# A change to a kernel

A Trainium2 kernel in raw Bass. Each change is traced through the code before it is run; then its result is given, and at the end why.

## The inputs

From the reference program:

~~~python
D_MODEL = 1024
BATCH = 1
SEQ = 512
DEPTH = 2
PLE_DIM = 256
N_A = DEPTH // 2
N_B = DEPTH - N_A
SB_HEAD_DIM = 64
SB_HEADS = D_MODEL // SB_HEAD_DIM
SB_WIDTH = SB_HEADS * SB_HEAD_DIM
DIFF_QK_DIM = 64
DIFF_V_DIM = 2 * DIFF_QK_DIM
DIFF_HEADS = D_MODEL // DIFF_V_DIM
DIFF_QK_WIDTH = DIFF_HEADS * DIFF_QK_DIM
DIFF_WIDTH = DIFF_HEADS * DIFF_V_DIM
N_BUCKETS = 32
MAX_DISTANCE = 128
BLOCK_Q = 128
EPS = 1e-6
NEG_INF = -1e30
kernel_name = "yoco_stickbreak_diffattn_hybrid"
_drawn_inputs = setup_inputs
def setup_inputs(seed: int = 0) -> dict:
    key = jax.random.key(seed)
    ks = jax.random.split(key, 18)
    def nrm(k, shape, scale):
        return jax.random.normal(k, shape, jnp.float32) * scale
    def gain(k, shape):
        return 1.0 + 0.02 * jax.random.normal(k, shape, jnp.float32)
    fan = D_MODEL ** -0.5
    return {
        "x": nrm(ks[0], (BATCH, SEQ, D_MODEL), 1.0),
        "p": nrm(ks[1], (DEPTH, BATCH, SEQ, PLE_DIM), 1.0),
        "attn_norm": gain(ks[2], (DEPTH, D_MODEL)),
        "w_in_a": nrm(ks[3], (N_A, D_MODEL, 4 * SB_WIDTH), fan),
        "w_out_a": nrm(ks[4], (N_A, SB_WIDTH, D_MODEL), SB_WIDTH ** -0.5),
        "kv_norm": gain(ks[5], (D_MODEL,)),
        "w_kv": nrm(ks[6], (D_MODEL, 2 * DIFF_QK_WIDTH + DIFF_WIDTH), fan),
        "w_q_b": nrm(ks[7], (N_B, D_MODEL, 2 * DIFF_QK_WIDTH + DIFF_WIDTH), fan),
        "diff_lambda": nrm(ks[8], (N_B, 4, DIFF_QK_DIM), 0.1),
        "diff_subln": gain(ks[9], (N_B, DIFF_V_DIM)),
        "w_out_b": nrm(ks[10], (N_B, DIFF_WIDTH, D_MODEL), DIFF_WIDTH ** -0.5),
        "rel_bias": nrm(ks[11], (N_BUCKETS, DIFF_HEADS), 0.5),
        "ple_norm": gain(ks[12], (DEPTH, D_MODEL)),
        "w_ple_proj": nrm(ks[13], (DEPTH, PLE_DIM, D_MODEL), PLE_DIM ** -0.5),
        "w_ple_gate": nrm(ks[14], (DEPTH, D_MODEL, D_MODEL), fan),
        "final_norm": gain(ks[15], (D_MODEL,)),
    }
def setup_inputs(seed=0):
    import zlib
    import numpy as np
    out = dict(_drawn_inputs(seed))
    spreads = {}
    factors = {'attn_norm': 3.943,
     'kv_norm': 6.016,
     'diff_subln': 25.184,
     'ple_norm': 41.932,
     'final_norm': 8.164}
    for name, (base, spread) in spreads.items():
        noise = np.random.default_rng([zlib.crc32(name.encode()), seed]).standard_normal(out[name].shape)
        drawn = base * np.exp(spread * noise) if base else spread * noise
        out[name] = __import__('jax').numpy.asarray(drawn.astype(out[name].dtype))
    for name, factor in factors.items():
        out[name] = (out[name] * factor).astype(out[name].dtype)
    return out
~~~

## The kernel

This version passes the check below. Parts that the changes do not touch are left out, as marked.

~~~python
from contextlib import ExitStack
import math
import numpy as np
import concourse.bass as bass
from concourse import mybir
F32 = mybir.dt.float32
F32R = mybir.dt.float32r
ALU = mybir.AluOpType
ACT = mybir.ActivationFunctionType
AX = mybir.AxisListType
D = 1024
S = 512
NT = D // 128
DP = 256
HEADS_A = 16
HEADS_B = 8
# ... lines 17 to 21 left out
U_G, U_V, U_Q, U_O, U_P, U_T, U_LAYER = 0, 8, 16, 32, 40, 44, 52
R_G, R_Q, R_O, R_P, R_T, R_LAYER = 0, 8, 24, 32, 40, 48
UNITS = 2 * U_LAYER
BW = 640
GROUPS = [[(3, 0), (2, 128)], [(1, 0)], [(0, 0)]]
GCOLS = [384, 384, 512]
NGA = 3 * HEADS_A
NSB = 4 * HEADS_B
Q_TILES = [0, 5, 10, 16, 21, 26, 30, 32, 32]
Q_READ, Q_HI, Q_LO, Q_WEIGHTS = (2, 3, 5, 6.25), (2.5, 3.5, 5.5, 6.5), (3, 4, 6, 7), (0, 1, 4, 7)
G_BANKS = [2, 3, 4, 5]
V_BANKS = [[6, 7, 0, 1], [2, 3, 6, 7]]
O_BANKS = [0, 1, 2, 3]
P_BANKS = [6, 7, 0, 1]
# ... lines 36 to 41 stand in the diff
            return where.enter_context(nc.sbuf_tensor(name, shape, dt))
        def sem(name):
            return ctx.enter_context(nc.semaphore(name))
        bank = [ctx.enter_context(nc.psum_tensor(f"bank{i}", [128, 512], F32)) for i in range(8)]
        h = sb("h", [128, NT * S])
        ph = [sb(f"split{i}_hi", [128, NT * S], F32R) for i in range(2)]
        pl = [sb(f"split{i}_lo", [128, NT * S], F32R) for i in range(2)]
        gp = sb("gp", [128, NT * S])
        wf = sb("w_f32", [128, 2, UNIT])
# ... lines 51 to 63 left out
        lam = sb("lam", [128, 4])
        tb = sb("table_sb", [NB + 1, HEADS_B])
        small = sb("small", [128, 16])
        tA, tB = ExitStack(), ExitStack()
        with tA:
            vph = sb("v_cols_hi", [128, 2, 4, 128], F32R, tA)
            vpl = sb("v_cols_lo", [128, 2, 4, 128], F32R, tA)
            neg1 = sb("neg1", [128, 128], F32R, tA)
# ... lines 72 to 81 stand in the diff
        with tB:
            e1 = sb("e1", [128, 4, S], F32, tB)
            e2 = sb("e2", [128, 2, S], F32, tB)
            bt = sb("bias_tile", [128, 2, S], F32, tB)
# ... lines 86 to 92 stand in the diff
        toh = e1_flat[0:NB + 1, BW:2 * BW]
        brow = [e1_flat[:, 2 * BW:3 * BW], e2_flat[:, 0:BW]]
        s_x = [sem(f"s_x{i}") for i in range(4)]
        s_cst = sem("s_cst")
# ... lines 97 to 105 left out
        s_unit = sem("s_unit")
        s_ple = sem("s_ple")
        s_read = sem("s_read")
# ... lines 109 to 122 left out
        s_z = sem("s_z")
        s_abs = sem("s_abs")
        s_ex = sem("s_ex")
        s_ln = sem("s_ln")
# ... lines 127 to 132 stand in the diff
        s_pl = sem("s_pl")
        s_av = sem("s_av")
        s_vp = sem("s_vp")
        s_og = sem("s_og")
# ... lines 137 to 144 left out
        s_p = sem("s_p")
        s_pfh = sem("s_pfh")
# ... lines 147 to 173 left out
        def X(which, k, part=slice(0, S)):
            return which[:, k * S + part.start:k * S + part.stop]
        def tile(buf, k):
            return buf[:, k * S:(k + 1) * S] if isinstance(k, int) else buf[:, bass.ds(k * S, S)]
# ... lines 178 to 210 left out
        def _(pe):
# ... lines 212 to 223 left out
            def unit(u, slot, which, r, ready=None):
                open_unit(u, slot, r)
                for k in range(NT):
                    if ready is not None:
                        pe.wait_ge(ready[0], ready[1] + k + 1)
                    last = product(slot, which, k, k == 0, k == NT - 1)
                last.then_inc(s_unit, 1)
            def stat(v):
                pe.wait_ge(s_ss, 9 * (v + 1))
                last = pe.matmul(bank[6][:, :], lhsT=ones[:, :], rhs=ssq[:, :], start=True, stop=True)
                for i in range(4) if v in (0, 2) else ():
                    last = pe.matmul(bank[7][:, i:i + 1], lhsT=ssq[:, 128 * i:128 * i + 128],
# ... lines 236 to 246 left out
            def values(L):
                for half in range(2):
                    if half == 1:
                        pe.wait_ge(s_read, L * R_LAYER + R_G + NT)
                    for j in range(4):
                        u = L * U_LAYER + U_V + 4 * half + j
                        pe.wait_ge(s_wl, u + 1)
                        for i in range(4):
# ... lines 255 to 257 left out
                            for kk in range(2):
                                k = 2 * j + kk
                                c = slice(512 * kk, 512 * kk + 512)
                                last = mm3(bank[V_BANKS[half][i]][:, :], X(ph[0], k, rows), X(pl[0], k, rows),
                                           wh[:, j, c], wl[:, j, c], k == 0, k == NT - 1)
                            if j == 3 and i < 3:
                                last.then_inc(s_vres, 1)
                        last.then_inc(s_unit, 1)
# ... lines 266 to 268 left out
            def scores_a(a, am, P):
# ... lines 270 to 277 left out
                rows = slice(64 * hd, 64 * hd + 64)
                for n, (i, off) in enumerate(GROUPS[g]):
                    w = S - 128 * i
                    o = z[:, off:off + w]
                    kc, qc = slice(128 * i, 128 * i + 128), slice(128 * i, S)
                    last = mm3(o, kh[rows, par, kc], kl[rows, par, kc], qh[rows, par, qc], ql[rows, par, qc],
                               n == 0, True)
                n = len(GROUPS[g])
# ... lines 286 to 306 stand in the diff
                par = (am // 6) % 2
                o = bank[6 + hd]
                pe.wait_ge(s_pl, a + 1)
# ... lines 310 to 313 left out
                for i, off in GROUPS[g]:
                    w = S - 128 * i
                    last = mm3(o[:, 128 * i:S], vph[:, par, i, :], vpl[:, par, i, :],
                               awh[:, am % 2, off:off + w], awl[:, am % 2, off:off + w], i == 3, True)
                last.then_inc(s_av, 1)
            def block_a(P, Pm, dense, attend):
                a0 = P * 6 - 6 if isinstance(P, int) else P * 6 + (-6)
                u0 = P * 2 + U_Q
                for l in range(6):
                    am = (Pm * 6 + l - 6) % 12
                    a = a0 + l
                    first = isinstance(a, int) and a == 0
# ... lines 326 to 332 stand in the diff
                        if l % 2 == 0:
                            open_unit(u0 + c, slot, P * 2 + (R_Q + c))
                        for k in range(4 * (l % 2), 4 * (l % 2) + 4):
                            last = product(slot, 0, k, k == 0, k == NT - 1)
                        if l % 2:
                            last.then_inc(s_unit, 1)
                    if attend and first:
                        scores_a(a, am, P)
                    if not dense and l > 0:
                        out_early(0, l - 1, (0, 1))
                    if attend and not (isinstance(a, int) and a < 3):
                        heads_a(a - 3, (am - 3) % 12, P if l >= 3 else P - 1)
# ... lines 345 to 349 left out
            def out_early(L, k, units):
                for c in units:
                    if k == 0:
                        pe.wait_ge(s_wl, L * U_LAYER + U_O + c + 1)
                        if c < 2:
                            pe.wait_ge(s_read, L * R_LAYER + R_O + c - 1)
                        elif L == 0:
                            pe.wait_ge(s_we, NGA - 2)
                        else:
                            pe.wait_ge(s_ttr, 2 * NSB)
# ... lines 360 to 378 left out
            def transposes(a):
                hd, i = a // 4, 3 - a % 4
                pe.wait_ge(s_pr, a + 1)
                for j in (2, 3, 1, 0):
# ... lines 383 to 391 left out
                    last = pe.transpose(bank[b][:, c:c + 128], e1[:, a % 4, 128 * j:128 * j + 128], trif[:, :])
                last.then_inc(s_tr, 1)
            def head_b(hd):
                if hd > 0:
                    pe.wait_ge(s_on, hd)
                for j in (2, 3, 1, 0):
                    w = S - 128 * j
                    _, _, c, copy = PT[j]
                    pe.wait_ge(s_pte, 3 * hd + 1 + copy)
                    v = slice(UNIT * j + 128 * hd, UNIT * j + 128 * hd + 128)
                    last = mm3(bank[7][:, 128 * j:S], ph[1][:, v], pl[1][:, v],
                               pth[:, c:c + w], ptl[:, c:c + w], j == 2, True)
                last.then_inc(s_pv, 1)
            def head_stat(hd):
                pe.wait_ge(s_osq, hd + 1)
                if hd < HEADS_B - 1:
                    pe.wait_ge(s_pte, 3 * hd + 4)
                pe.matmul(bank[6][:, :], lhsT=ones[:, :], rhs=sq[:, :], start=True, stop=True).then_inc(s_nst, 1)
            def block_b(P):
                for l in range(8):
                    a = 8 * P + l - 8
                    if 0 < a < NSB:
                        scores_b(a, P)
                    if P == 4 and 1 <= l < 6:
                        out_early(1, l - 1, (0, 1))
                    if P < 4:
                        for m in range(Q_TILES[l], Q_TILES[l + 1]):
                            c, k = m // 8, m % 8
                            if k == 0:
                                open_unit(U_LAYER + U_Q + 4 * P + c, c, R_LAYER + R_Q + 4 * P + c)
                            last = product(c, 0, k, k == 0, k == NT - 1)
                            if k == NT - 1:
                                last.then_inc(s_unit, 1)
                    if a == 0:
                        scores_b(a, P)
                    tail_b(a)
            def tail_b(a):
                if a >= 6 and (a - 6) % 4 == 0 and (a - 6) // 4 < HEADS_B:
                    head_b((a - 6) // 4)
                if 2 <= a < NSB + 2:
                    transposes(a - 2)
                if a >= 8 and a % 4 == 0:
                    head_stat((a - 8) // 4)
            def gate_project(L):
                v = 2 * L
                for k, c in [(0, 0), (1, 0), (0, 1), (1, 1)] + [(k, c) for k in range(2, NT) for c in range(2)]:
                    if k == 0:
                        pe.wait_ge(s_wl, L * U_LAYER + U_G + c + 1)
                    pe.wait_ge(s_xl, 8 * v + k + 1)
                    last = product(c, 0, k, k == 0, k == NT - 1, G_BANKS[c])
                    if k == NT - 1:
                        last.then_inc(s_unit, 1)
                for n in range(2, NT):
                    if n == (4, 2)[L]:
                        stat(v)
                    pe.wait_ge(s_wl, L * U_LAYER + U_G + n + 1)
                    if n >= 4:
                        pe.wait_ge(s_read, L * R_LAYER + R_G + n - 3)
                    for k in range(NT):
                        last = product(n % 4, 0, k, k == 0, k == NT - 1, G_BANKS[n % 4])
                    last.then_inc(s_unit, 1)
            def rest(L):
                base = L * U_LAYER
                for k, n in ((6, 0), (6, 1), (6, 2), (7, 0), (6, 3), (7, 1), (7, 2), (7, 3)):
                    pe.wait_ge(s_ol, NT * L + k + 1)
                    last = product(n, 0, k, False, k == NT - 1, O_BANKS[n])
                    if k == NT - 1:
                        last.then_inc(s_unit, 1)
                for n in range(4, NT):
                    pe.wait_ge(s_wl, base + U_O + n + 1)
                    pe.wait_ge(s_read, L * R_LAYER + R_O + n - 3)
                    for k in range(NT):
                        last = product(n % 4, 0, k, k == 0, k == NT - 1, O_BANKS[n % 4])
                    last.then_inc(s_unit, 1)
                pe.wait_ge(s_pfl, L + 1)
                fh, fl = psplit[L]
                for n in range(4):
                    pe.wait_ge(s_wl, base + U_P + n + 1)
                    for nn in range(2):
                        r = 2 * n + nn
                        if r >= 2:
                            pe.wait_ge(s_read, L * R_LAYER + R_P + r - (5 if r < 4 else 3))
                        for kk in range(2):
                            c = slice(128 * (2 * nn + kk), 128 * (2 * nn + kk) + 128)
                            last = mm3(bank[P_BANKS[r % 4]][:, :], wh[:, n, c], wl[:, n, c], fh[:, kk, :], fl[:, kk, :],
                                       kk == 0, kk == 1)
                        last.then_inc(s_ple if nn == 0 else s_unit, 1)
                pe.wait_ge(s_read, L * R_LAYER + R_P + 6)
# ... lines 480 to 485 left out
            block_a(1, 1, True, True)
            with pe.Fori(1, 4) as it:
                block_a(it * 2, 0, True, True)
                block_a(it * 2 + 1, 1, True, True)
            block_a(8, 0, False, True)
            for a in range(NGA, NGA + 3):
                for k in range(2 * (a - NGA), 2 * (a - NGA) + 2):
                    out_early(0, k, (2, 3))
# ... lines 494 to 500 stand in the diff
            values(1)
            pe.wait_ge(s_idn, 2)
            for P in range(5):
                block_b(P)
            for a in range(NSB, NSB + 5):
                for k in ((0, 1), (), (2, 3), (4,), (5,))[a - NSB]:
                    out_early(1, k, (2, 3))
                if a == NSB + 1:
                    out_early(1, 5, (0, 1))
                tail_b(a)
            rest(1)
            stat(4)
        @block.scalar
        def _(act):
            def split_hi(u, slot, gain):
                if gain:
                    act.wait_ge(s_wg, u + (1 - U_LAYER))
                elif isinstance(u, int):
                    act.wait_ge(s_wd[slot % 2], 16 * (u // 2) + 16)
                act.wait_ge(s_unit, u - 3) if not isinstance(u, int) or u > 3 else None
                act.activation(wh[:, slot, :], wf[:, slot % 2, :], ACT.Copy).then_inc(s_wh, 1)
            def split_hi_loop(it, c, step, slot):
                act.wait_ge(s_wd[slot % 2], it * (8 * step) + (16 * (c // 2) + 16))
                act.wait_ge(s_unit, it * step + (c - 3))
                act.activation(wh[:, slot, :], wf[:, slot % 2, :], ACT.Copy).then_inc(s_wh, 1)
            def square(v, k, src):
                act.wait_ge(s_ss, k + (9 * v + 1))
                act.activation(sq[:, :], src, ACT.Square).then_inc(s_sq, 1)
            def norm(v):
                act.preload_act_table_set("natural_log_exp_and_others")
                act.wait_ge(s_stat, v + 1)
                act.activation(rms[:, :], bank[6][:, :], ACT.Ln, scale=1.0 / D, bias=EPS).then_inc(s_lnr, 1)
                if v in (0, 2):
                    act.activation(rmc[:, :], bank[7][:, 0:4], ACT.Ln, scale=1.0 / D, bias=EPS).then_inc(s_lnr, 1)
# ... lines 535 to 553 left out
            def values(L):
                act.wait_ge(s_rms, NORMED[2 * L])
                for half in range(2):
                    for j in range(4):
                        c = L * U_LAYER + U_V + j + 2
                        slot = (j + 2) % 4
                        if L == 1:
                            act.wait_ge(s_wg, half * 4 + (c + 1 - U_LAYER))
                            act.wait_ge(s_unit, half * 4 + (c - 3))
                            act.activation(wh[:, slot, :], wf[:, slot % 2, :], ACT.Copy).then_inc(s_wh, 1)
# ... lines 564 to 566 left out
                            act.activation(toh, oh, ACT.Copy, scale=tb[:, hd:hd + 1]).then_inc(s_toh, 1)
# ... lines 568 to 571 left out
                    for i in range(4):
                        if i < 3:
                            act.wait_ge(s_vres, half * 3 + (6 * L + i + 1))
                        else:
                            act.wait_ge(s_unit, half * 4 + (L * U_LAYER + U_V + 4))
# ... lines 577 to 579 left out
                if L == 1:
                    bias_out(HEADS_B - 1)
            def bias_out(hd):
                act.wait_ge(s_bst, 2 * hd + 2)
                act.dma_start(scratch[hd], brow[hd % 2]).then_inc(s_bout[hd % 2], 16)
            def stream_hi(v, k, scale):
                act.activation(tile(ph[v % 2], k), tile(h, k), ACT.Copy, scale=scale).then_inc(s_xh, 1)
            def slot_a(a, am, P, Pm, l, dense, attend):
                qh, ql, kh, kl = aqk
# ... lines 589 to 605 stand in the diff
                    w = GCOLS[b % 3]
                    act.wait_ge(s_tri, a - 1)
# ... lines 608 to 613 stand in the diff
                    if isinstance(P, int):
                        split_hi(2 * P + c, slot, False)
                    else:
                        it, b = P_it[0]
                        split_hi_loop(it, c + 2 * b, 4, slot)
                if attend and not last:
                    act.wait_ge(s_abs, a + 1)
                    act.activation(buf, buf, ACT.Exp, scale=-1.0).then_inc(s_ex, 1)
                if dense and l in (2, 4):
                    which = l // 2 - 1
                    act.wait_ge(s_read, P * 2 + (R_Q + which + 1))
                    if not (isinstance(P, int) and P < 2):
                        act.wait_ge(s_z, P * 6 - 6)
                    act.activation((qh, kh)[which][:, Pm, :], tmp[:, which, :], ACT.Copy,
                                   scale=(0.125, 1.0)[which]).then_inc(s_qh, 1)
                if attend and not last:
                    act.wait_ge(s_ex, a + 1)
                    act.activation(buf, buf, ACT.Ln, bias=1.0).then_inc(s_ln, 1)
            P_it = [None]
            def block_a(P, Pm, dense, attend):
                for l in range(6):
                    slot_a(P * 6 + (l - 6), (Pm * 6 + l - 6) % 12, P, Pm, l, dense, attend)
            def split_heads(L, p, done):
                act.wait_ge(s_unit, L * U_LAYER + U_O)
                act.wait_ge(s_og, done)
                act.activation(X(ph[0], p), tile(gp, p), ACT.Copy).then_inc(s_oh, 1)
            def out_project(L):
                v = 2 * L + 1
                def body(it):
                    for j in range(4):
                        k = it * 4 + j
                        u = L * U_LAYER + U_O + k + (4 if k < 2 else 2)
                        if k < 2 or k >= 4:
                            split_hi(u, u % 4, False)
                        act.wait_ge(s_read, it * 4 + (L * R_LAYER + R_O + j + 1))
                        stream_hi(v, k, gcol(3 + L, k))
                        square(v, k, tile(h, k))
                        if k == 3:
                            embed(L)
                for it in range(2):
# ... lines 654 to 660 stand in the diff
                    split_hi(u + 2, (u + 2) % 4, False)
                norm(2 * L + 1)
                act.preload_act_table(ACT.Sigmoid)
                v = 2 * L + 2
                for n in range(NT):
                    u = L * U_LAYER + U_T + n
                    act.wait_ge(s_read, L * R_LAYER + R_T + n + 1)
                    act.activation(tmp[:, n % 2, :], tmp[:, n % 2, :], ACT.Sigmoid).then_inc(s_sig, 1)
# ... lines 669 to 674 left out
                    if L == 1:
                        act.activation(tile(gp, n), tile(h, n), ACT.Copy, scale=gcol(5, n)).then_inc(s_hgain, 1)
                    if n == NT - 2 and u + 3 < UNITS:
                        split_hi(u + 3, (u + 3) % 4, gained(u + 3))
            def slot_b(a):
                if a % 4 == 0 and 0 <= a < NSB:
                    hd = a // 4 + 1
                    if 2 <= hd < HEADS_B:
                        act.wait_ge(s_ttr, 8 * (hd - 1))
                        load_bias(hd)
                if a >= 7 and (a - 7) % 4 == 0:
                    hd = (a - 7) // 4
                    act.wait_ge(s_pv, hd + 1)
                    if hd > 0:
                        act.wait_ge(s_nst, hd)
                    act.activation(sq[:, :], bank[7][:, :], ACT.Square).then_inc(s_osq, 1)
                if a >= 9 and a % 4 == 1:
                    hd = (a - 9) // 4
# ... lines 693 to 695 left out
                    act.activation(ssq[:, :], bank[6][:, :], ACT.Ln, scale=1.0 / 128, bias=EPS)\
# ... lines 697 to 707 left out
            def copies_b(a):
                for n in range(3):
                    hd, r = divmod(a - 3 - n, 4)
                    if r == 0 and 0 <= hd < HEADS_B:
# ... lines 712 to 715 left out
                        act.activation(pth[:, c:c + w], bank[b][:, 0:w], ACT.Copy).then_inc(s_pth, 1)
            def load_bias(hd):
                src = scratch[hd].rearrange("p n -> (p n)")[127:127 + 128 * (BW - 1)]
# ... lines 719 to 724 left out
            def dense_b(P, l):
                if P < 4:
                    if l in Q_HI:
                        c = Q_HI.index(l)
                        act.wait_ge(s_read, R_LAYER + R_Q + 4 * P + c + 1)
# ... lines 730 to 753 left out
            with act.Fori(1, 4) as it:
                P_it[0] = (it, 0)
                block_a(it * 2, 0, True, True)
                P_it[0] = (it, 1)
                block_a(it * 2 + 1, 1, True, True)
            for l in range(6):
                slot_a(42 + l, (42 + l) % 12, 8, 0, l, False, True)
                split_heads(0, l, 2 * l + 3)
# ... lines 762 to 772 stand in the diff
            out_project(0)
            embed_gate(0)
            gate_project(1)
# ... lines 776 to 778 left out
            for i in range(2):
                act.wait_ge(s_bout[i], 16 * (HEADS_B // 2))
            load_bias(0)
            load_bias(1)
            for P in range(5):
                for l in range(8):
# ... lines 785 to 790 left out
                    if P == 4 and l in (1, 3):
                        split_hi(U_LAYER + U_O + 2 + l // 2, 2 + l // 2, False)
# ... lines 793 to 795 left out
            for a in range(NSB, NSB + 6):
                slot_b(a)
                copies_b(a)
                if a == NSB + 3:
# ... lines 800 to 806 stand in the diff
        @block.vector
        def _(dve):
            def split_lo(u, slot):
                dve.wait_ge(s_wh, u + 1)
                dve.tensor_tensor(wl[:, slot, :], wf[:, slot % 2, :], wh[:, slot, :], ALU.subtract)\
# ... lines 812 to 816 left out
            def stream_lo(v, k, gain):
                src, out, hi = tile(h, k), tile(pl[v % 2], k), tile(ph[v % 2], k)
                dve.wait_ge(s_xh, k + (8 * v + 1))
                if gain is None:
                    dve.tensor_tensor(out, src, hi, ALU.subtract).then_inc(s_xl, 1)
                else:
                    dve.scalar_tensor_tensor(out, src, gain, hi, ALU.mult, ALU.subtract).then_inc(s_xl, 1)
            def add_squares(v, k):
                dve.wait_ge(s_sq, k + (8 * v + 1))
                dve.wait_ge(s_ss, k + (9 * v + 1))
                dve.tensor_tensor(ssq[:, :], ssq[:, :], sq[:, :], ALU.add).then_inc(s_ss, 1)
            def scaled(u, b, t):
                dve.wait_ge(s_unit, u + 1)
                dve.tensor_tensor(tmp[:, t, :], bank[b][:, :], rms[:, :], ALU.mult).then_inc(s_read, 1)
# ... lines 831 to 840 left out
            def values(L):
                dve.wait_ge(s_silu, NT * (L + 1))
                for half in range(2):
# ... lines 844 to 847 left out
                    for i in range(4):
                        dst = slice(UNIT * i + 512 * half, UNIT * i + 512 * half + 512)
                        dve.wait_ge(s_vh, 8 * L + 4 * half + i + 1)
                        dve.scalar_tensor_tensor(pl[1][:, dst], bank[V_BANKS[half][i]][:, :], rmc[:, i:i + 1],
                                                 ph[1][:, dst], ALU.mult, ALU.subtract).then_inc(s_vl, 1)
                if L == 1:
                    bias_row(HEADS_B - 1)
            def bias_row(hd):
# ... lines 856 to 858 left out
                dve.tensor_copy(brow[hd % 2][:, 0:512], bank[4][:, :]).then_inc(s_bst, 1)
                dve.tensor_copy(brow[hd % 2][:, 512:BW], bank[5][:, 0:BW - 512]).then_inc(s_bst, 1)
            def slot_a(a, am, P, Pm, l, dense, attend):
                qh, ql, kh, kl = aqk
                if dense and l in (2, 4):
                    which = l // 2 - 1
                    scaled(P * 2 + (U_Q + which), which, which)
                if dense and l in (3, 5):
                    which = (l - 3) // 2
                    dst, hi = (ql, kl)[which], (qh, kh)[which]
                    dve.wait_ge(s_qh, P * 2 + (which + 1))
                    dve.scalar_tensor_tensor(dst[:, Pm, :], tmp[:, which, :], (0.125, 1.0)[which],
                                             hi[:, Pm, :], ALU.mult, ALU.subtract).then_inc(s_qk, 1)
                if attend and not (isinstance(a, int) and (a < 1 or a > NGA)):
# ... lines 873 to 879 stand in the diff
                    w = GCOLS[b % 3]
                    dve.wait_ge(s_we, a - 1)
                    if not (isinstance(a, int) and a < 4):
                        dve.wait_ge(s_av, a - 3)
                    dve.tensor_copy(awh[:, b % 2, 0:w], aw[:, b % 2, 0:w]).then_inc(s_ph, 1)
# ... lines 885 to 890 stand in the diff
                if dense and l in (0, 2):
# ... lines 892 to 898 stand in the diff
            def head_out(a, hd, P, l):
                p = P - 2
                rows = slice(64 * hd, 64 * hd + 64)
                t = gp[rows, p * S:(p + 1) * S] if isinstance(p, int) else gp[rows, bass.ds(p * S, S)]
                dve.wait_ge(s_av, a - 3)
                dve.tensor_tensor(t, bank[6 + hd][rows, :], t, ALU.mult).then_inc(s_og, 1)
            def block_a(P, Pm, dense, attend):
                for l in range(6):
                    slot_a(P * 6 + (l - 6), (Pm * 6 + l - 6) % 12, P, Pm, l, dense, attend)
            def split_heads(L, p):
                dve.wait_ge(s_oh, NT * L + p + 1)
                dve.tensor_tensor(X(pl[0], p), tile(gp, p), X(ph[0], p), ALU.subtract).then_inc(s_ol, 1)
            def out_project(L):
                v = 2 * L + 1
                def body(it):
                    for j in range(4):
                        c = L * U_LAYER + U_O + j
                        k = it * 4 + j
                        u = L * U_LAYER + U_O + k + (4 if k < 2 else 2)
                        if k < 2 or k >= 4:
                            split_lo(u, u % 4)
                        dve.wait_ge(s_unit, it * 4 + (c + 1))
                        dve.tensor_tensor(tile(h, k), tile(h, k), bank[O_BANKS[j]][:, :],
                                          ALU.add).then_inc(s_read, 1)
                        stream_lo(v, k, gcol(3 + L, k))
                        if k == NT - 1:
# ... lines 925 to 931 stand in the diff
            def embed_gate(L):
                for n in range(4):
                    u = L * U_LAYER + U_P + n
                    split_lo(u + 2, (u + 2) % 4)
                    for nn in range(2):
                        dve.wait_ge(s_ple if nn == 0 else s_unit, 4 * L + n + 1 if nn == 0 else u + 1)
                        dve.tensor_copy(tile(gp, 2 * n + nn), bank[P_BANKS[(2 * n + nn) % 4]][:, :]).then_inc(s_read, 1)
                v = 2 * L + 2
                clear(v)
                dve.wait_ge(s_rms, NORMED[2 * L + 1])
                for n in range(NT):
                    u = L * U_LAYER + U_T + n
                    scaled(u, n % 2, n % 2)
                    t = tmp[:, n % 2, :]
                    dve.wait_ge(s_sig, NT * L + n + 1)
                    dve.tensor_tensor(t, t, tile(gp, n), ALU.mult).then_inc(s_gm, 1)
                    dve.wait_ge(s_gm, NT * L + n + 1)
                    dve.tensor_tensor(tile(h, n), tile(h, n), t, ALU.add).then_inc(s_hg, 1)
# ... lines 950 to 957 left out
            def combine(a):
# ... lines 959 to 968 left out
                dve.scalar_tensor_tensor(e1[:, a % 4, 0:w], e2[:, a % 2, 0:w], small[:, c + 7:c + 8],
                                         e1[:, a % 4, 0:w], ALU.mult, ALU.add).then_inc(s_pr, 1)
# ... lines 971 to 1093 left out
            for k in FINAL[0]:
                dve.tensor_tensor(tile(h, k), tile(gp, k), rms[:, :], ALU.mult).then_inc(s_fin[0], 1)
        @block.gpsimd
        def _(pool):
# ... lines 1098 to 1107 left out
            def add_squares(v, k):
                pool.wait_ge(s_sq, 8 * v + k + 1)
                pool.wait_ge(s_ss, 9 * v + k + 1)
                pool.tensor_tensor(ssq[:, :], ssq[:, :], sq[:, :], ALU.add).then_inc(s_ss, 1)
            def value_columns(n, slot):
                for src, dst in ((ph[1], vph), (pl[1], vpl)):
                    view = src[:, :].rearrange("p (i c) -> p i c", i=4)
                    pool.tensor_copy(dst[:, slot, :, :], view[:, :, bass.ds(n * 128, 128)]).then_inc(s_vp, 1)
            def pair_columns(P, Pm):
# ... lines 1117 to 1128 stand in the diff
                n = UNIT // per
                pool.wait_ge(s_wd[u % 2], 16 * (u // 2) + 16)
                col = gn[:, g * NT + k0:g * NT + k0 + n].rearrange("p (k o) -> p k o", o=1).to_broadcast([128, n, per])
                pool.tensor_tensor(t, t, col, ALU.mult).then_inc(s_wg, 1)
            def gate_head(a):
                hd = (a - 10) // 4
                pool.wait_ge(s_on, hd + 1)
                pool.tensor_tensor(tile(gp, hd), ssq[:, :], tile(gp, hd), ALU.mult).then_inc(s_og, 1)
# ... lines 1137 to 1143 left out
            for n in range(U_Q - U_V):
                gain(U_LAYER + U_V + n, 1, 512)
                if n < 4:
                    for m in range(2 * n, 2 * n + 2):
# ... lines 1148 to 1150 left out
                        pool.tensor_scalar(tile(gp, m), tile(gp, m), sub[:, 0:1], None, ALU.mult).then_inc(s_silc, 1)
# ... lines 1152 to 1183 left out
def kernel(x, p, attn_norm, w_in_a, w_out_a, kv_norm, w_kv, w_q_b, diff_lambda, diff_subln, w_out_b,
# ... lines 1185 to 1219 left out
    scratch = nc.dram_tensor("bias_rows", (HEADS_B, 128, BW), F32, kind="Internal").ap()
# ... lines 1221 to 1224 left out
~~~

## The check

Each version is built for the chip and then run in the instruction-level simulator with its race detector on. The run must end, and the outputs must be finite and agree with the reference within bounds. A version can fail by a data race, a semaphore race, a deadlock, NaN or inf, wrong values, a read of memory that it has not written, or a refusal by the build. The simulator fills memory that was never written with NaN and refuses most reads of bytes that still belong to an earlier tile. The race detector takes semaphore waits and drains, with what follows from them, as order. Queue order serves between TensorE's matmuls and transposes, except in the row-tile case below; on another engine it does not order a compute instruction's write after an earlier compute instruction's read, whatever the distance. It also counts as data races, when nothing orders them, two engines on one PSUM bank and 32-partition quadrant, reads included; two matmuls from different row tiles of one tiling mode into one bank and quadrant; and two Pool instructions in which different Q7 cores both read or both write the same 16 partitions, the cores being counted from each operand's start partition. A wait on an engine's compute instruction covers its earlier compute instructions. Most reads of SBUF or PSUM bytes last written under another tensor's name are refused, padding included.

## Change 1, to the kernel above

~~~diff
--- before.py
+++ after.py
@@ -36,6 +36,9 @@
 FINAL = [[0, 2, 3, 5, 6], [1, 4, 7]]
 NORMED = [2, 3, 5, 6, 7]
 COPIES = [(6, 1024, 256), (5, 512, 512), (4, 0, 512)]
+TAILS = [slice(128, 384), slice(0, 384)]
+def tails(P, m):
+    return P * 4 + (2 * (m // 3) + min(m % 3 + 1, 2) - 4)
 def build(nc, xT, pT, w_units, gains, subln, lamp, table, onehot, scratch, outT):
     with ExitStack() as ctx:
         def sb(name, shape, dt=F32, where=ctx):
@@ -72,10 +75,12 @@
             future = sb("future", [128, 2, 128], F32R, tA)
             idr = sb("identity_r", [128, 128], F32R, tA)
             tri = sb("tri", [128, 128], F32R, tA)
-            asp = sb("sp", [128, 2, S], F32, tA)
+            asp = sb("sp", [128, 3, S], F32, tA)
             aw = sb("w_att", [128, 2, S], F32, tA)
-            alh = sb("l_hi", [128, 4, S], F32R, tA)
-            all_ = sb("l_lo", [128, 4, S], F32R, tA)
+            alh = sb("l_hi", [128, 2, S], F32R, tA)
+            all_ = sb("l_lo", [128, 2, S], F32R, tA)
+            tsh = sb("tail_hi", [128, 2, 384], F32R, tA)
+            tsl = sb("tail_lo", [128, 2, 384], F32R, tA)
             awh = sb("wa_hi", [128, 2, S], F32R, tA)
             awl = sb("wa_lo", [128, 2, S], F32R, tA)
             aqk = [sb(n, [128, 2, S], F32R, tA) for n in ("a_qh", "a_ql", "a_kh", "a_kl")]
@@ -86,7 +91,7 @@
             pth = sb("pt_hi", [128, 1280], F32R, tB)
             ptl = sb("pt_lo", [128, 1280], F32R, tB)
             bqk = [[sb(f"b_{n}{q}", [128, 2, S], F32R, tB) for q in "hl"] for n in ("k1", "k2", "q1", "q2")]
-        pstage = [asp, e2]
+        pstage = [asp[:, 0:2, :], e2[:, :, :]]
         psplit = [(aqk[0], aqk[1]), (bqk[0][0], bqk[0][1])]
         e1_flat, e2_flat = e1[:, :, :].rearrange("p a n -> p (a n)"), e2[:, :, :].rearrange("p a n -> p (a n)")
         oh = e1_flat[0:NB + 1, 0:BW]
@@ -127,6 +132,9 @@
         s_sp = sem("s_sp")
         s_lh = sem("s_lh")
         s_ll = sem("s_ll")
+        s_ts = sem("s_ts")
+        s_th = sem("s_th")
+        s_tl = sem("s_tl")
         s_tri = sem("s_tri")
         s_we = sem("s_we")
         s_ph = sem("s_ph")
@@ -286,21 +294,22 @@
                 last = pe.matmul(z[:, 0:128 * n], lhsT=idr[:, :], rhs=future[:, 0:n, :], start=False, stop=True,
                                  skip_group_check=True)
                 last.then_inc(s_z, 1)
-            def logsums(a, am):
+            def logsums(a, am, P, m):
                 g = am % 3
                 z = bank[2 + am % 4]
                 pe.wait_ge(s_ll, a + 1)
-                for i, off in GROUPS[g]:
-                    for j in range(i, 4):
-                        gj = 2 - j if j < 2 else 0
-                        slot = (am - g + gj) % 4
-                        src = dict(GROUPS[gj])[j]
-                        w = S - 128 * j
-                        o = z[:, off + 128 * (j - i):off + 128 * (j - i) + w]
-                        st = tri if j == i else neg1
-                        for part in (alh, all_):
-                            last = pe.matmul(o, lhsT=st[:, :], rhs=part[:, slot, src:src + w], start=False,
-                                             stop=True, skip_group_check=True)
+                if g > 0:
+                    pe.wait_ge(s_tl, tails(P, m - 1))
+                terms = [(tri, off, part[:, am % 2, off:off + S - 128 * i])
+                         for i, off in GROUPS[g] for part in (alh, all_)]
+                if g == 0:
+                    terms += [(neg1, 256, part[:, am % 2, 0:128]) for part in (alh, all_)]
+                else:
+                    w = TAILS[g - 1].stop - TAILS[g - 1].start
+                    terms += [(neg1, 128, part[:, g - 1, 0:w]) for part in (tsh, tsl)]
+                for st, off, logs in terms:
+                    last = pe.matmul(z[:, off:off + logs.shape[-1]], lhsT=st[:, :], rhs=logs, start=False,
+                                     stop=True, skip_group_check=True)
                 last.then_inc(s_tri, 1)
             def heads_a(a, am, P):
                 g, hd = am % 3, (am // 3) % 2
@@ -326,7 +335,7 @@
                     if attend and not first:
                         scores_a(a, am, P)
                     if attend and not (isinstance(a, int) and a < 2):
-                        logsums(a - 2, (am - 2) % 12)
+                        logsums(a - 2, (am - 2) % 12, P, l - 2)
                     if dense and l < 4:
                         c = l // 2
                         slot = (2 * Pm + c) % 4
@@ -494,7 +503,7 @@
                 if a == NGA + 1:
                     out_early(0, 5, (0, 1))
                 if a < NGA + 2:
-                    logsums(a - 2, (a - 2) % 12)
+                    logsums(a - 2, (a - 2) % 12, 8, a - 2 - 42)
                 heads_a(a - 3, (a - 3) % 12, 8)
             rest(0)
             gate_project(1)
@@ -589,17 +598,21 @@
                 last = isinstance(a, int) and a >= NGA
                 if attend and not last:
                     w = GCOLS[am % 3]
-                    buf = asp[:, am % 2, 0:w]
+                    buf = asp[:, am % 3, 0:w]
                     act.wait_ge(s_z, a + 1)
-                    if not (isinstance(a, int) and a < 2):
-                        act.wait_ge(s_ll, a - 1)
+                    if not (isinstance(a, int) and a < 3):
+                        act.wait_ge(s_ll, a - 2)
+                        if am % 3 < 2:
+                            act.wait_ge(s_tl, tails(P, l - 3))
+                        if am % 3 == 0:
+                            act.wait_ge(s_ts, tails(P, l - 2))
                     act.activation(buf, bank[2 + am % 4][:, 0:w], ACT.Abs).then_inc(s_abs, 1)
                 if attend and not (isinstance(a, int) and (a < 1 or a > NGA)):
                     b = (am - 1) % 12
                     act.wait_ge(s_sp, a)
                     if not (isinstance(a, int) and a < 3):
                         act.wait_ge(s_tri, a - 2)
-                    act.activation(alh[:, b % 4, 0:GCOLS[b % 3]], asp[:, b % 2, 0:GCOLS[b % 3]],
+                    act.activation(alh[:, b % 2, 0:GCOLS[b % 3]], asp[:, b % 3, 0:GCOLS[b % 3]],
                                    ACT.Copy).then_inc(s_lh, 1)
                 if attend and not (isinstance(a, int) and (a < 2 or a > NGA + 1)):
                     b = (am - 2) % 12
@@ -608,6 +621,13 @@
                     if not (isinstance(a, int) and a < 4):
                         act.wait_ge(s_pl, a - 3)
                     act.activation(aw[:, b % 2, 0:w], bank[2 + b % 4][:, 0:w], ACT.Exp).then_inc(s_we, 1)
+                    if b % 3 < 2:
+                        t = TAILS[b % 3]
+                        act.wait_ge(s_ts, tails(P, l - 2))
+                        if not (isinstance(a, int) and a < 5):
+                            act.wait_ge(s_tri, a - 3)
+                        act.activation(tsh[:, b % 3, 0:t.stop - t.start], asp[:, b % 3, t], ACT.Copy)\
+                           .then_inc(s_th, 1)
                 if dense and l in (0, 2):
                     c = U_Q + 2 + l // 2
                     slot = (2 * Pm + 2 + l // 2) % 4
@@ -654,7 +674,7 @@
                     body(it)
             def embed(L):
                 act.wait_ge(s_p, 16 * (L + 1))
-                act.activation(psplit[L][0][:, :, :], pstage[L][:, :, :], ACT.Copy).then_inc(s_pfh, 1)
+                act.activation(psplit[L][0][:, :, :], pstage[L], ACT.Copy).then_inc(s_pfh, 1)
             def embed_gate(L):
                 for n in range(4):
                     u = L * U_LAYER + U_P + n
@@ -762,11 +782,11 @@
                 if l in (2, 4):
                     split_hi(U_O + 1 + l // 2, 1 + l // 2, False)
             for a in range(NGA, NGA + 2):
-                slot_a(a, a % 12, 9, 1, 0, False, True)
+                slot_a(a, a % 12, 9, 1, a - NGA, False, True)
             split_heads(0, 6, 15)
             split_heads(0, 7, 17)
             act.wait_ge(s_ol, NT)
-            act.dma_start(pstage[0][:, :, :], pT[0].rearrange("k p t -> p k t")).then_inc(s_p, 16)
+            act.dma_start(pstage[0], pT[0].rearrange("k p t -> p k t")).then_inc(s_p, 16)
             act.dma_start(oh, onehot).then_inc(s_tb, 16)
             act.wait_ge(s_tb0, 1)
             act.dma_start(tb[0:NB, :], table).then_inc(s_tb, 16)
@@ -800,7 +820,7 @@
                     split_heads(1, 6, HEADS_A + 8)
             split_heads(1, 7, HEADS_A + 9)
             act.wait_ge(s_ol, 2 * NT)
-            act.dma_start(pstage[1][:, :, :], pT[1].rearrange("k p t -> p k t")).then_inc(s_p, 16)
+            act.dma_start(pstage[1], pT[1].rearrange("k p t -> p k t")).then_inc(s_p, 16)
             out_project(1)
             embed_gate(1)
             norm(4)
@@ -873,7 +893,7 @@
                     b = (am - 1) % 12
                     w = GCOLS[b % 3]
                     dve.wait_ge(s_lh, a)
-                    dve.tensor_tensor(all_[:, b % 4, 0:w], asp[:, b % 2, 0:w], alh[:, b % 4, 0:w],
+                    dve.tensor_tensor(all_[:, b % 2, 0:w], asp[:, b % 3, 0:w], alh[:, b % 2, 0:w],
                                       ALU.subtract).then_inc(s_ll, 1)
                 if attend and not (isinstance(a, int) and (a < 2 or a > NGA + 1)):
                     b = (am - 2) % 12
@@ -885,6 +905,12 @@
                     dve.wait_ge(s_ph, a - 1)
                     dve.tensor_tensor(awl[:, b % 2, 0:w], aw[:, b % 2, 0:w], awh[:, b % 2, 0:w],
                                       ALU.subtract).then_inc(s_pl, 1)
+                    if b % 3 < 2:
+                        t = TAILS[b % 3]
+                        w = t.stop - t.start
+                        dve.wait_ge(s_th, tails(P, l - 2))
+                        dve.tensor_tensor(tsl[:, b % 3, 0:w], asp[:, b % 3, t], tsh[:, b % 3, 0:w],
+                                          ALU.subtract).then_inc(s_tl, 1)
                 if attend and not (isinstance(a, int) and (a < 6 or a > NGA + 3)) and (am - 6) % 3 == 0:
                     hd = ((am - 6) // 3) % 2
                     head_out(a, hd, P, l)
@@ -892,7 +918,7 @@
                     split_lo(P * 2 + (U_Q + 2 + l // 2), (2 * Pm + 2 + l // 2) % 4)
                 if attend and not (isinstance(a, int) and a >= NGA):
                     w = GCOLS[am % 3]
-                    buf = asp[:, am % 2, 0:w]
+                    buf = asp[:, am % 3, 0:w]
                     dve.wait_ge(s_ln, a + 1)
                     dve.scalar_tensor_tensor(buf, bank[2 + am % 4][:, 0:w], 0.0, buf, ALU.max, ALU.add)\
                        .then_inc(s_sp, 1)
@@ -925,7 +951,7 @@
                             add_squares(v, k)
                         if k == 4:
                             dve.wait_ge(s_pfh, L + 1)
-                            dve.tensor_tensor(psplit[L][1][:, :, :], pstage[L][:, :, :], psplit[L][0][:, :, :],
+                            dve.tensor_tensor(psplit[L][1][:, :, :], pstage[L], psplit[L][0][:, :, :],
                                               ALU.subtract).then_inc(s_pfl, 1)
                 for it in range(2):
                     body(it)
@@ -1117,12 +1143,26 @@
                 if not (isinstance(P, int) and P < 2):
                     pool.wait_ge(s_av, P * 6 - 6)
                 value_columns(P, Pm)
+            def tail_sum(P, m):
+                g = m % 3
+                pool.wait_ge(s_ll, P * 6 + (m - 5))
+                own, later = ((256, 384), (0, 128)) if g == 0 else ((128, 384), (128, 384))
+                out = asp[:, g, own[0]:own[1]]
+                pool.tensor_tensor(out, out, asp[:, 0, later[0]:later[1]], ALU.add).then_inc(s_ts, 1)
+            def block_a(P, Pm):
+                for m in (0, 1):
+                    tail_sum(P, m)
+                if not (isinstance(P, int) and P == 8):
+                    pair_columns(P, Pm)
+                for m in (3, 4):
+                    tail_sum(P, m)
             pool.wait_ge(s_vl, 8)
             pair_columns(0, 0)
-            pair_columns(1, 1)
+            block_a(1, 1)
             with pool.Fori(1, 4) as it:
-                pair_columns(it * 2, 0)
-                pair_columns(it * 2 + 1, 1)
+                block_a(it * 2, 0)
+                block_a(it * 2 + 1, 1)
+            block_a(8, 0)
             def gain(u, g, per):
                 k0 = 0 if per == 128 else 2 * (u % 4)
                 t = wf[:, u % 2, :].rearrange("p (k c) -> p k c", c=per)
~~~

### Trace

1. Hunks in order.
- `TAILS`, `tails(P, m)`: column slices and a semaphore count.
- SBUF: `asp` 2 to 3 slots, `alh`/`all_` 4 to 2, new `tsh`, `tsl` [128,2,384].
- `pstage` becomes APs.
- New `s_ts`, `s_th`, `s_tl`.
- PE `logsums` uses one summed tail for groups 1 and 2; two callers pass P and m.
- ACT: `Abs` slot `am % 3` with new waits; `alh` slot `b % 2`; new `tsh` copy; epilogue `l` is `a - NGA`; stage DMAs use the AP.
- DVE: `all_` re-slotted, new `tsl` subtract, `asp` re-slotted, `pstage` AP.
- Pool: new `tail_sum` on `asp`, and `block_a` around `pair_columns`.

2. Space and placement. `asp` adds 2048 bytes, `alh` and `all_` lose 4096 each, and `tsh` and `tsl` add 3072 each: 2048 + 6144 − 8192 = 0. The start of `asp` and of `aqk` stay where they were, so `asp[:, 0:2, :]` covers the old bytes. Closed.

3. Is the algebra kept? With L3 at slot 0 columns 0:128 and L2 at 128:384, the old g=0 terms were tri on both and neg1 of L3 at z 256:384. The new `(neg1, 256, part[:, am % 2, 0:128])` is the same. For g=1 the old terms were L2 at 128:384 and L3 at 256:384. `tail_sum` with m=0 makes `asp[0,256:384] += asp[0,0:128]`, and `TAILS[0]` takes 128:384 into z at 128, width 256. For g=2, m=1 adds slot 0 128:384 to slot 1 128:384; `TAILS[1]` takes 0:384 into z 128:512. L1, L2 and L3 all land right. Closed.

4. Counts. `tails(1,0)=4+0+1-4=1`, `(1,1)=2`, `(1,2)=2`, `(1,3)=3`, `(1,4)=4`; `tails(P,-1)` and `tails(P,-2)` are 4P−4. A middle block, P=4, m=0 gives 13, after 12 from three blocks. P=8, m=4 gives 32, the total. ACT's epilogue a=48, l=0 uses `tails(9,-2)=32`, right for b=46; a=49 has b=47 and no tail. DVE's epilogue calls are left out, so their `l` is not judged.

5. Reuse of `asp`. Is slot a%3 free at `Abs`? Occupant a−3 was read by the split, covered by `act.wait_ge(s_ll, a - 2)`. Its tail copies are covered by `s_tl >= tails(P, l - 3)`. Slot 0 is also read by Pool's m=1 sum, covered by `s_ts >= tails(P, l - 2)`: at P=1, l=3 that is 2. Slot 2 has no tail. Closed.

6. Reuse of `alh`, `all_`, `tsh`, `tsl`. The write of `alh` for a−1 replaces a−3, and `s_tri >= a-2` means logsums(a−3) is done. `all_` follows through `s_lh`. The `tsh` write for a−2 replaces a−5, whose reader is logsums(a−4), covered by `act.wait_ge(s_tri, a - 3)`. For a=5 that is 2, so logsums(1) is done. `tsl` follows through `s_th`. Closed.

7. Deadlock? At a=3 ACT waits for `s_tl >= 1`, which DVE gives in slot 2 after ACT's copy in slot 2, and for `s_ts >= 2`, which needs only `s_ll >= 2`, also DVE slot 2. PE logsums(a−2) needs tail a−3, from slot a−1. Pool's `pair_columns(P)` waits `s_av >= 6P-6`, reached in PE slot l=2, and its m=3 tail is first needed at l=5. Heads of pair P run only from block P+1. P=8 skips the columns, as before. No cycle shows; part of the DVE call list is left out.

8. Pool's first access to `asp`. `pool.wait_ge(s_ll, P * 6 + (m - 5))` is 1 for P=1, m=0: the split of a=0 has finished, so writing slot 0 is ordered after ACT's and DVE's reads. `tsh` waits for `s_ts`, so it reads the sum. Closed for the other engines.

9. Pool against itself. Instruction m=0 writes `asp[:, 0, 256:384]`; the next Pool instruction, m=1, reads `asp[:, 0, 128:384]`. Does a wait cover that write? The only wait between them is `s_ll >= 2`; none names `s_ts`. Can it follow through others? s_ll=2 is DVE's split of a=1, in slot 2, after `s_lh >= 2`. ACT's copy for a=1 waits on `s_sp >= 2` and, in slot 2, nothing on `s_ts`: `Abs` at a=2 has neither new wait, and a<3. ACT's `act.wait_ge(s_ts, tails(P, l - 2))`, value 1, comes later in slot 2, behind both that copy and the `Exp`. `s_sp` of a=1 rests on `s_ln`, `s_ex`, `s_abs`, `s_z` of a=1. None needs `s_ts`. So nothing makes s_ll=2 follow the first sum.

10. Does Pool's queue order serve? The operands share partitions 0 to 127, so each Q7 core reads what it wrote; the Trainium skill's GPSIMD page gives the stale-byte hazard for partitions of a different core, and that form is absent. On silicon this pair may well be benign. The check, though, takes waits and drains as order and grants queue order to TensorE alone. The kernel itself waits on its own increments for such pairs: `dve.wait_ge(s_ph, a-1)` straight after the copy that raises it, `act.wait_ge(s_abs, a + 1)` before `Exp` on the same buffer, and Pool's `add_squares` on `s_ss`. The new pair has no such wait.

11. Middle and last trips. At P=4, m=1 waits `s_ll >= 20` for a=19, whose copy again precedes ACT's wait for `s_ts >= 13`. For m=3 and m=4 the same shape recurs: s_ll for a=6P−2 comes before ACT's wait on the m=3 sum. P=8 repeats it. The pair is unordered in every block, on any schedule.

12. Remaining places. The `pstage[0]` DMA comes after `s_ol`, which follows all attention. The new operands are SBUF fp32 or F32R, with no PSUM operand on Pool. `s_ts`, `s_th` and `s_tl` each have one incrementing engine, in a fixed order. No fault found.

13. Weighing. The algebra, the slot reuse and the counts hold. The one opening is the read in `tail_sum(P, 1)`, and likewise in `tail_sum(P, 4)`, of columns 256:384 of slot 0, written by the adjacent Pool instruction with no wait on `s_ts`; it is met first at P=1. The forecast is a data race there, with some doubt over whether same-core Pool order is accepted.

Verdict before the run: it fails with a data race (chance of passing: 30 in 100).

### Result

The version failed with a data race.

~~~text
RaceCondition: Single-core race (core 0)
READ(sp) without proper synchronization with prior op WRITE(sp) which is Pool instruction #13, but this READ is only synchronized with Pool instructions through #10.
Prior Instruction I-6778 :  PL TensorTensor wait:S[s_ll]>=1 out=[dt.float32@sp_set+256:[[1536, 128], [1, 128]]] in=[dt.float32@sp_set+256:[[1536, 128], [1, 128]], dt.float32@sp_set:[[1536, 128], [1, 128]]] op=AluOpType.add  update:S[s_ts]++1
Current Instruction I-6780 :  PL TensorTensor wait:S[s_ll]>=2 out=[dt.float32@sp_set+640:[[1536, 128], [1, 256]]] in=[dt.float32@sp_set+640:[[1536, 128], [1, 256]], dt.float32@sp_set+128:[[1536, 128], [1, 256]]] op=AluOpType.add  update:S[s_ts]++1
~~~

## Trying a fix

Step 9 found this fault: I-6778, Pool instruction #13, writes sp+256, width 128, and I-6780 reads sp+128, width 256, under `s_ll` >= 2 only, covering Pool through #10. `tail_sum(P, 4)` repeats it; both group 1 sums need the preceding `s_ts` count.

~~~diff
--- before.py
+++ after.py
@@ -1147,4 +1147,6 @@
                 g = m % 3
                 pool.wait_ge(s_ll, P * 6 + (m - 5))
+                if g == 1:
+                    pool.wait_ge(s_ts, tails(P, m - 1))
                 own, later = ((256, 384), (0, 128)) if g == 0 else ((128, 384), (128, 384))
                 out = asp[:, g, own[0]:own[1]]
~~~

The new wait asks for 4P-3 at m=1 and 4P-1 at m=4, exactly the count after the preceding group 0 sum. That sum is earlier on Pool and needs nothing from the waiting one, so no deadlock is added. Each group 1 sum's `s_ts` increment still comes after that of the group 0 sum before it. Slot 0 rewrites already follow its last Pool read through the `Abs` wait on `s_ts`. The remaining doubt is a hidden fault, such as the left-out DVE epilogue arguments. Chance of passing: 88 in 100.

The patched version passed the check.

The run confirms that the added `s_ts` waits close the reported race and bring no deadlock, wrong count or second fault under this check; the patched version was not run on a chip. The patch cures the fault and keeps the summed tails. It gives up only the chance for a group 1 sum to start before the group 0 sum has finished. The wait for m=4 was not tested apart from the one for m=1.

## Why change 1 failed

The deciding rule is the check's: only waits and drains, with what follows from them, order one Pool instruction after another, also where both use the same partitions. Before the change, Pool did not touch `asp`, and the later logs were added by TensorE matmuls into `z`, where queue order serves.

The chip is unclear. Each Q7 core reads only its own partitions here, and the Trainium skill's GPSIMD page reports stale reads for partitions of a different core.

The trace in hindsight. The forecast was right. Step 9 decided it, and it holds: it traced why `s_ll` = 2 does not follow the first sum. Step 13's doubt, whether the check accepts Pool order on the cores' own partitions, is settled: it does not. Step 11's claim for later blocks recounts correctly (`s_ll` >= 20 against `s_ts` >= 13 at P=4), but the message reports only the P=1 pair. Steps 4 and 7 left part of DVE's calls open; the passing run of the patched version, which leaves those calls as they were, shows no fault in them.

To carry over. When a change adds a Pool instruction that reads what an earlier one wrote, look for a drain or a wait between them that covers the first one: on its own semaphore, on that of a later Pool compute instruction, or on a count that is traced to follow from it; a wait on the shared producer's count does not by itself cover it.
